# A change to a kernel

A Trainium2 kernel in Tile. Each change is traced through the code before it is run; then its result is given, and at the end why.

## The inputs

From the reference program:

~~~python
D_MODEL = 1024
BATCH = 1
SEQ = 256
DEPTH = 2
N_MIXERS = 2
N_LAYERS_A = (DEPTH + 1) // 2
N_LAYERS_B = DEPTH // 2
A_HEADS = 16
A_HEAD_DIM = D_MODEL // A_HEADS
A_GROUPS = ((128, 1), (512, 4), (2048, 16))
A_N_GROUPS = len(A_GROUPS)
A_PAD = A_GROUPS[-1][0]
Q_BLOCK = 128
B_INNER = 2 * D_MODEL
B_HEADS = 4
B_HEAD_DIM = B_INNER // B_HEADS
B_CONV = 4
B_QKV_BLOCK = 4
B_CHUNK = 128
D_FF = 4 * D_MODEL
PLE_DIM = 256
EPS = 1e-6
NEG_INF = -1e30
kernel_name = 'hybrid_dilated_attn_mlstm_trunk'
_first_inputs = setup_inputs
~~~

The reference program's inputs, by name, type and shape:

~~~text
x: float32 [1, 256, 1024]
p: float32 [2, 1, 256, 256]
a_norm: float32 [1, 1024]
a_w_qkv: float32 [1, 1024, 9216]
a_q_gain: float32 [1, 3, 64]
a_k_gain: float32 [1, 3, 64]
a_w_o: float32 [1, 1024, 1024]
b_norm: float32 [1, 1024]
b_w_up: float32 [1, 1024, 4096]
b_conv_w: float32 [1, 4, 2048]
b_conv_b: float32 [1, 2048]
b_w_q: float32 [1, 512, 4, 4]
b_w_k: float32 [1, 512, 4, 4]
b_w_v: float32 [1, 512, 4, 4]
b_w_gate: float32 [1, 6144, 8]
b_b_gate: float32 [1, 8]
b_h_gain: float32 [1, 2048]
b_skip: float32 [1, 2048]
b_w_down: float32 [1, 2048, 1024]
mlp_norm: float32 [2, 1024]
mlp_w1: float32 [2, 1024, 4096]
mlp_w2: float32 [2, 4096, 1024]
ple_norm: float32 [2, 1024]
ple_w_gate: float32 [2, 1024, 1024]
ple_w_proj: float32 [2, 256, 1024]
~~~

## The kernel

This version passes the check below. Parts that the changes do not touch are left out, as marked.

~~~python
from contextlib import ExitStack
import numpy as np
import concourse.bass as bass
import concourse.bacc as bacc
import concourse.tile as tile
from concourse import mybir
from concourse.bass_utils import run_bass_kernel_spmd
F32 = mybir.dt.float32
F32R = mybir.dt.float32r
I32 = mybir.dt.int32
AF = mybir.ActivationFunctionType
ALU = mybir.AluOpType
AX = mybir.AxisListType
PSUM = bass.MemoryType.PSUM
D, S, P = 1024, 256, 128
KT = D // P
FF = 4 * D
NI = 2 * D
H, HD = 16, 64
GROUPS = ((128, 1), (512, 4), (2048, 16))
BH = 4
EPS = 1e-6
BIG = 1e30
RSQRT_MAGIC = 1597463007.0
UC = 2048
HU = 512
SC = 384
PI = np.array([16 * c + 4 * b + a for a in range(4) for b in range(4) for c in range(16)])
def _blocks(no, ks, singles=0):
    n = no - singles
    os = [(o, o + 1) for o in range(0, n, 2)] + [(o,) for o in range(n, no)]
    return [(b, list(ks)) for b in os]
def _qkv():
    out = []
    for qt in range(4):
        out += [(qt, ("qk", g)) for g in range(3)] + [(qt, ("v", 0))]
        if qt % 2 == 0:
            out.append((qt, ("v", 2)))
    return out
def _tiles(blocks):
    return [(o, k) for b, ks in blocks for k in ks for o in b]
B_PROJ = _blocks(8, range(2))
B_WOA = _blocks(8, range(6))
B_WOB = _blocks(8, range(6, 8), 2)
B_W1 = _blocks(32, range(8))
B_W2 = _blocks(8, range(32), 8)
B_GATE = _blocks(8, range(8), 2)
B_XM = _blocks(16, range(8))
B_Z = _blocks(4, range(8))
B_WD = (_blocks(8, range(8)), _blocks(8, range(8), 2))
SEQ = {}
UNITS = []
def _add(name, n):
    SEQ[name] = len(UNITS)
    UNITS.extend([name] * n)
# ... lines 56 to 63 left out
CORE = (("z0", 2), ("z1", 2), ("z2", 2), ("z3", 2), ("wd0", 4), ("proj1", 1), ("wd1", 4))
# ... lines 65 to 69 left out
NU = len(UNITS)
PCOL = {}
# ... lines 72 to 76 left out
NP = _pc
RCOL = {"wkr": (0, 256), "g0": (256, 512), "g1": (768, 512), "g2": (1280, 512)}
NR = 1792
CCOL = {"tri": (0, 128), "mA": (128, 256), "m32": (384, 32)}
NC_ = 416
# ... lines 82 to 97 left out
def build(tc, a):
    nc = tc.nc
    ctx = ExitStack()
    with ctx:
        _build(ctx, tc, nc, a)
def _build(ctx, tc, nc, a):
    def pool(n, b=1, c=ctx, **k):
        if "space" not in k:
            k["reuse_waits"] = "tile"
        return c.enter_context(tc.tile_pool(name=n, bufs=b, **k))
    base = pool("base")
    rawp, hip, lop = pool("raw", 3), pool("hi", 3 * UC // HU), pool("lo", 3 * UC // HU)
    psa = pool("psa", 3, space=PSUM)
# ... lines 111 to 114 left out
    dve = nc.vector
    mm = nc.tensor.matmul
    raw, hi, lo = {}, {}, {}
    def dma(u):
        if u < NU:
            raw[u] = rawp.tile([P, UC], F32, name="raw")
            nc.sync.dma_start(raw[u], a["w"][u])
    def split(u, c, back=None):
        if u >= NU:
            return
        n = u, c * 512 // HU
        if c * 512 % HU == 0:
            hi[n] = hip.tile([P, HU], F32R, name="hi")
            lo[n] = lop.tile([P, HU], F32R, name="lo")
        s = slice(c * 512, c * 512 + 512)
        d = slice(c * 512 % HU, c * 512 % HU + 512)
        with tc.high_priority(offset=-(BACK if back is None else back)):
            act(hi[n][:, d], raw[u][:, s], AF.Copy)
            dve.tensor_tensor(lo[n][:, d], raw[u][:, s], hi[n][:, d], op=ALU.subtract)
    def weights(u, c, w):
        n, c = (u, c // HU), c % HU
        return hi[n][:, c:c + w], lo[n][:, c:c + w]
    CH = 512
    WARM = 9
    BACK = 100
    LQ, LS, LD = 7, 11, 4
    fill = {}
    clock = [0]
    ahead = [7]
    lead = [LQ]
    LV = 6
    LT = 3
    PX = 30
    SA = 2
    SB = 6
    DF = 3
    GT, HS, HO = (4, 6, 7), (6, 12, 18, 24), (0, 2, 5, 7)
    ST0 = 3.5
    ST1 = 1
    TQ = 4
    TA = (12, 7)
    def at(slot, f, *args):
        fill.setdefault(slot, []).append((f, args))
    def open_slot():
        u, c = divmod(clock[0], 4)
        while ahead[0] < clock[0] + lead[0]:
            ahead[0] += 1
            split(*divmod(ahead[0], 4))
        if c == 0:
            dma(u + LD)
        return u, c
    def close_slot():
        for f, args in fill.pop(clock[0], []):
            f(*args)
        clock[0] += 1
    xctx0 = ExitStack()
    x = pool("x0", c=xctx0, side="right").tile([P, KT, S], F32, name="x")
    prm = base.tile([P, NP], F32, name="prm")
    ident = base.tile([P, P], F32, name="ident")
    ones = base.tile([P, P], F32, name="ones")
    dve.memset(ones, 1.0)
    nc.sync.dma_start(prm, a["prm"])
    for u in range(2):
        raw[u] = rawp.tile([P, UC], F32, name="raw")
# ... lines 179 to 183 left out
    first = base.tile([P, 1], F32, name="first")
    act(first, ones[:, 0:1], AF.Exp)
    warm = psm.tile([P, 512], F32, name="sm")
    for _ in range(WARM):
        mm(warm[:, 0:128], ones, ones, start=True, stop=True)
    def pr(n):
        o, w = PCOL[n]
        return prm[:, o:o + w]
    hA = [base.tile([P, KT, S], F32R, name=f"h{n}") for n in "hl"]
    sqp = pool("sq", 2)
    class Stats:
        def __init__(self):
            self.n = 0
        def add(self, xp):
            t = sqp.tile([P, 512], F32, name="sqa" if self.n == 0 else "sqt", bufs=1)
            act(t, xp.rearrange("p a b -> p (a b)"), AF.Square)
            if self.n == 0:
                self.acc = t
            else:
                dve.tensor_tensor(self.acc, self.acc, t, op=ALU.add)
            self.n += 1
        def total(self):
            self.s = sqp.tile([P, S], F32, name="ssum", bufs=1)
            dve.tensor_tensor(self.s, self.acc[:, 0:256], self.acc[:, 256:512], op=ALU.add)
            self.ps = psm.tile([P, 512], F32, name="sm")
            for b in range(2):
                mm(self.ps[:, 256 + b:257 + b], self.s[:, b * P:(b + 1) * P], ones[:, 0:1], start=True, stop=True)
        def ms_eps(self):
            v = sqp.tile([P, 2], F32, name="v")
            dve.tensor_scalar(v, self.ps[:, 256:258], 1.0 / D, EPS, op0=ALU.mult, op1=ALU.add)
            return v
    def rsqrt(y, v, shape):
        t = sqp.tile(shape, F32, name="rt")
        dve.tensor_scalar(y.bitcast(I32), v.bitcast(I32), -0.5, RSQRT_MAGIC, op0=ALU.mult, op1=ALU.add)
        for _ in range(3):
            dve.tensor_tensor(t, y, y, op=ALU.mult)
            dve.scalar_tensor_tensor(t, t, -0.5, v, op0=ALU.mult, op1=ALU.mult)
            dve.scalar_tensor_tensor(y, t, 1.5, y, op0=ALU.add, op1=ALU.mult)
    def spread(ps, col, out):
        dg = sqp.tile([P, 2, P], F32, name="dg", bufs=1)
        for b in range(2):
            dve.tensor_scalar(dg[:, b], ident, col[:, b:b + 1], None, op0=ALU.mult)
        for b in range(2):
            mm(ps[:, b * P:(b + 1) * P], ones, dg[:, b], start=True, stop=True)
        act(out, ps[:, 0:256], AF.Copy)
    def scaled(h, k, xk, g):
        act(h[0][:, k], xk, AF.Copy, scale=g[:, k:k + 1])
        dve.scalar_tensor_tensor(h[1][:, k], xk, g[:, k:k + 1], h[0][:, k], op0=ALU.mult, op1=ALU.subtract)
    def rstd_rows(st, power):
        rb = sqp.tile([P, S], F32, name="rb")
        def finish():
            v = st.ms_eps()
            r = sqp.tile([P, 2], F32, name="r")
            if power == 2:
                dve.reciprocal(r, v)
            else:
                rsqrt(r, v, [P, 2])
            spread(st.ps, r, rb)
        at(clock[0] + SA, st.total)
        at(clock[0] + SB, finish)
        return rb
    def stream(blocks, rhs, done, defer=0):
        i = 0
        for os, ks in blocks:
            n = len(os)
            acc = psa.tile([P, n, S], F32, name="acc")
            for k in ks:
                for q, o in enumerate(os):
                    if i % 4 == 0:
                        u, c = open_slot()
                    wh, wl = weights(u, (i % 16) * P, P)
                    h, l = rhs(k)
                    first, last = k == ks[0] and q == 0, k == ks[-1]
                    mm(acc[:, q], wh, h, start=first, stop=False, skip_group_check=n > 1)
                    mm(acc[:, q], wh, l, start=False, stop=False, skip_group_check=n > 1)
                    mm(acc[:, q], wl, h, start=False, stop=last, skip_group_check=n > 1)
                    if last and q == n - 1:
                        if defer and i < 16:
                            at(clock[0] + defer, done, os, acc)
                        else:
                            done(os, acc)
                    if i % 4 == 3:
                        close_slot()
                    i += 1
    def from_h(h):
        return lambda k: (h[0][:, k], h[1][:, k])
    actx = ExitStack()
    atp = pool("attn", c=actx)
    nd = atp.tile([P, 2, SC], F32, name="nd")
# ... lines 273 to 276 left out
    for j in range(4):
        for k in (2 * j, 2 * j + 1):
            scaled(hA, k, x[:, k], pr("gA"))
        split(0, j, 0)
    for j in range(4):
        split(1, j, 0)
    for j in range(4):
        st.add(x[:, 2 * j:2 * j + 2])
    hW = [atp.tile([P, KT, P], F32R, name=f"hW{n}") for n in "hl"]
    epsx = atp.tile([P, 2], F32, name="epsx")
    rx = atp.tile([P, 4], F32, name="rx")
    kg = atp.tile([P, 3], F32, name="kg")
    kgain = atp.tile([P, 3, 8], F32, name="kgain")
# ... lines 290 to 292 left out
    def first_stats():
        st.total()
        sw = atp.tile([P, P], F32, name="sw")
        dve.tensor_copy(sw[:, 0:64], st.s[:, 192:256])
        dve.tensor_copy(sw[:, 64:128], st.s[:, 0:64])
        for n, t in ((2, st.s[:, 64:192]), (3, sw)):
            mm(st.ps[:, 256 + n:257 + n], t, ones[:, 0:1], start=True, stop=True)
        v = atp.tile([P, 4], F32, name="v4")
        dve.tensor_scalar(v, st.ps[:, 256:260], 1.0 / D, EPS, op0=ALU.mult, op1=ALU.add)
        dve.tensor_scalar(epsx, v[:, 0:2], EPS, None, op0=ALU.mult)
        rsqrt(rx, v, [P, 4])
    def wrap():
        for n in range(2):
            act(hW[n][:, :, 0:64], hA[n][:, :, 192:256], AF.Copy)
            act(hW[n][:, :, 64:128], hA[n][:, :, 0:64], AF.Copy)
    at(0, first_stats)
    at(8, wrap)
    pj = base.tile([P, KT, S], F32, name="pj")
    rep = pj.rearrange("p a b -> p (a b)")[:, 0:NR]
    mcomp = base.tile([P, 16, 4], F32, name="mcomp")
    wgX = base.tile([P, 16, 8], F32, name="wgX")
    wgM = base.tile([P, 16, 8], F32, name="wgM")
    def small_products():
        nc.sync.dma_start(rep, a["rep"])
        wq, wk, wv = (pr(n).rearrange("p (k j) -> p k j", j=4) for n in ("wq", "wk", "wv"))
        t2 = atp.tile([P, 16, 8], F32, name="t2")
        def contract(out, w, name, n, add=None):
            o, c = RCOL[name]
            r = rep[:, o:o + c].rearrange("p (k n j) -> p k n j", n=n, j=4)
            t = atp.tile([P, 16, 8, 4], F32, name="ct")[:, :, :n]
            for k in range(0, 16, 8):
                nc.gpsimd.tensor_tensor(t[:, k:k + 8], w[:, k:k + 8, None, :].to_broadcast([P, 8, n, 4]),
                                        r[:, k:k + 8], op=ALU.mult)
            for j in range(2):
                nc.gpsimd.tensor_tensor(t[:, :, :, j], t[:, :, :, j], t[:, :, :, j + 2], op=ALU.add)
            nc.gpsimd.tensor_tensor(out, t[:, :, :, 0], t[:, :, :, 1], op=ALU.add)
            if add is not None:
                nc.gpsimd.tensor_tensor(add, add, out, op=ALU.add)
        for n, c in enumerate(((mcomp, wq, "wkr", 4), (wgX, wq, "g0", 8), (t2, wk, "g1", 8, wgX), (wgM, wv, "g2", 8))):
            at(clock[0] + 4 * n + 1, contract, *c)
    at(44, small_products)
    oT = [atp.tile([P, KT, S], F32R, name=f"oT{n}") for n in "hl"]
    QT, KTt, VT = {}, {}, {}
    STAT = {}
    def qk_stats(b, acc):
        sq = atp.tile([P, 8, HD], F32, name="sqh")
        act(sq, acc.rearrange("p (h d) -> p h d", d=HD), AF.Square)
        if b == 0:
            STAT["ss"] = atp.tile([P, 2, 8], F32, name="ss", bufs=2)
        dve.tensor_reduce(STAT["ss"][:, b], sq, axis=AX.X, op=ALU.add)
    def qk_norm(accs):
        v = atp.tile([P, 2, 8], F32, name="vqk", bufs=2)
        dve.scalar_tensor_tensor(v, STAT["ss"], 1.0 / HD, epsx[:, :, None].to_broadcast([P, 2, 8]), op0=ALU.mult, op1=ALU.add)
        f = atp.tile([P, 2, 8], F32, name="fqk", bufs=2)
        rsqrt(f, v, [P, 2, 8])
        n = atp.tile([P, 2, 512], F32, name="nqk")
        for b in range(2):
            dve.tensor_tensor(n[:, b].rearrange("p (h d) -> p h d", d=HD), accs[b].rearrange("p (h d) -> p h d", d=HD),
                              f[:, b, :, None].to_broadcast([P, 8, HD]), op=ALU.mult)
        return n
    def qk_turn(qt, g, ty, n):
        ps = pst.tile([P, 2, S], F32, name="tp")
# ... lines 355 to 357 left out
        t = [atp.tile([P, 2, S], F32R if g == 0 else F32, name=f"t{ty}{g}{n}", bufs=2) for n in ("hl" if g == 0 else "h")]
# ... lines 359 to 370 left out
    def v_tile(qt, g):
        n, c = (0, 2) if g == 0 else (1, 4)
        if (qt, n) not in VT:
            VT[qt, n] = atp.tile([P, c, 256], F32, name=f"v{n}", bufs=1 + n)
        return VT[qt, n]
    def v_out(qt, g, b, acc):
        vt = v_tile(qt, g)
        if g == 0:
            act(vt[:, b], acc, AF.Copy, scale=rx[:, b:b + 1])
            return
        c = 2 * b + (g == 2)
        n = b + 2 * (g == 2)
        for r, c4 in ((slice(0, 64), c), (slice(64, 128), (c + 1) % 4)):
            act(vt[r, c4], acc[r], AF.Copy, scale=rx[r, n:n + 1])
    def qkv_block(qt, what, g):
        u0 = clock[0] // 4
        accs = []
        for i in range(8):
            open_slot()
            for j in (2 * i, 2 * i + 1):
                b, k = divmod(j, 8)
                if k == 0:
                    pl, nm = (pss, "sc") if qt == 0 and g == 0 and what == "qk" and b == 0 else (psa, "acc")
                    accs.append(pl.tile([P, 512], F32, name=nm))
                wh, wl = weights(u0 + k // 4, k % 4 * 512, 512)
                if (what, g) == ("v", 2):
                    hh, hl = (t[:, k] for t in hW) if b else (t[:, k, 64:192] for t in hA)
                else:
                    hh, hl = (t[:, k, b * P:(b + 1) * P] for t in hA)
                mm(accs[b], hh, wh, start=(k == 0), stop=False)
                mm(accs[b], hh, wl, start=False, stop=False)
                mm(accs[b], hl, wh, start=False, stop=(k == 7))
# ... lines 403 to 416 left out
    INST = {}
    def scores(qt, i):
# ... lines 419 to 421 left out
        two = [(slice(r * HD, r * HD + HD), pss.tile([P, 512], F32, name="sc")[:, 0:SC]) for r in range(2)]
        for q, k, first, last in ((qh, kh, True, False), (qh, kl, False, False), (ql, kh, False, True)):
# ... lines 424 to 432 left out
        for r in range(2):
            j, ps = 2 * pair + r, two[r][1]
            sc = atp.tile([P, SC], F32, name="scs", bufs=2)
            m = atp.tile([P, 4], F32, name="m", bufs=8)
# ... lines 437 to 441 left out
    def turn(qt, i):
        pe, m = INST[qt, i]
        dve.reciprocal(m[:, 3:4], m[:, 2:3])
        dve.tensor_scalar(pe, pe, m[:, 3:4], None, op0=ALU.mult)
        ps = pst.tile([P, 2, S], F32, name="tp")
        psf = ps.rearrange("p a b -> p (a b)")[:, 0:SC]
        for k in range(3):
            nc.tensor.transpose(psf[:, k * P:(k + 1) * P], pe[:, k * P:(k + 1) * P], ident)
        pt = atp.tile([P, SC], F32, name="pt", bufs=4)
        act(pt, psf, AF.Copy)
        INST[qt, i] = pt
    OS = {}
    def values(qt, i):
        pair, b = divmod(i, 2)
        if i == 0:
            OS[qt] = psm.tile([P, 2, S], F32, name="sm")
# ... lines 458 to 469 left out
    def heads_done(qt):
        k = slice(2 * qt, 2 * qt + 2)
        act(oT[0][:, k], OS[qt], AF.Copy)
        dve.tensor_tensor(oT[1][:, k], OS[qt], oT[0][:, k], op=ALU.subtract)
    def attend(qt, t0, step):
        for i in range(4):
            at(t0 + int((2 * i + 1) * step) + LV, values, qt, i)
        for i in range(4):
            for r in range(2):
                at(t0 + int((2 * i + r) * step) + LT, turn, qt, 4 * (i // 2) + 2 * r + i % 2)
        for i in range(4):
            at(t0 + int(2 * i * step), scores, qt, i)
        at(t0 + int(7 * step) + LV + 1, heads_done, qt)
    for qt, (what, g) in _qkv():
# ... lines 484 to 486 left out
    lead[0] = LS
    def proj(layer, p, tags):
        ptile = p.tile([P, 2, S], F32, name="pT", tag=tags[0])
        nc.sync.dma_start(ptile, a["p"][layer])
        ph = [p.tile([P, 2, S], F32R, name=f"pT{n}", tag=tags[n]) for n in (1, 2)]
        def prep():
            act(ph[0], ptile, AF.Copy)
            dve.tensor_tensor(ph[1], ptile, ph[0], op=ALU.subtract)
        return prep, ph
    prep, ph = proj(0, atp, ("n0", "n1", "sqh"))
    prep()
    def span(os):
        return slice(os[0], os[-1] + 1)
    def proj_done(os, acc):
        act(pj[:, span(os)], acc, AF.Copy)
    stream(B_PROJ, from_h(ph), proj_done)
    def add_x(os, acc):
        with tc.high_priority(offset=PX):
            dve.tensor_tensor(x[:, span(os)], x[:, span(os)], acc, op=ALU.add)
    stream(B_WOA, from_h(oT), add_x)
    def next_h(os, h, g, stats, xx):
        for k in os:
            scaled(h, k, xx[:, k], pr(g))
        if os[-1] % 2:
            stats.add(xx[:, os[-1] - 1:os[-1] + 1])
    mst = Stats()
    def wob_done(os, acc):
        add_x(os, acc)
        next_h(os, hA, "gM0", mst, x)
    stream(B_WOB, from_h(oT), wob_done)
    actx.close()
    def mlp(layer, xx, h1, mst, hid, tmp, h2, g2, gst):
        def mid(os, acc):
            u = tmp.tile([P, 2, S], F32, name="u", bufs=2)
            act(u, acc, AF.Relu)
            s = tmp.tile([P, 2, S], F32, name="s", bufs=2)
            dve.tensor_tensor(s, u, u, op=ALU.mult)
            act(hid[0][:, span(os)], u, AF.Square)
            dve.tensor_tensor(hid[1][:, span(os)], s, hid[0][:, span(os)], op=ALU.subtract)
        r2 = rstd_rows(mst, 2)
        stream(B_W1, from_h(h1), mid)
        def fin(os, acc):
            t = tmp.tile([P, 2, S], F32, name="u", bufs=2)[:, 0]
            o = os[0]
            dve.tensor_tensor(t, acc[:, 0], r2, op=ALU.mult)
            dve.tensor_tensor(xx[:, o], xx[:, o], t, op=ALU.add)
            next_h(os, h2, g2, gst, xx)
        stream(B_W2, from_h(hid), fin)
    def gate(layer, h2, gst, tmp, finish):
        rb = rstd_rows(gst, 1)
        def done(os, acc):
            n = len(os)
            t = tmp.tile([P, 2, S], F32, name="u", bufs=2)[:, 0:n]
            dve.tensor_tensor(t, acc, rb[:, None, :].to_broadcast([P, n, S]), op=ALU.mult)
            g = tmp.tile([P, 2, S], F32, name="s", bufs=2)[:, 0:n]
            act(g, t, AF.Sigmoid)
            dve.tensor_tensor(t, g, pj[:, span(os)], op=ALU.mult)
            finish(os, t)
        stream(B_GATE, from_h(h2), done, DF)
    mctx = ExitStack()
    mp = pool("mlp0", c=mctx)
    hid = [mp.tile([P, 32, S], F32R, name=f"hid{n}") for n in "hl"]
    hgp = pool("hG", c=xctx0, side="right")
    hG = [hgp.tile([P, KT, S], F32R, name=f"hG{n}") for n in "hl"]
    gst = Stats()
    mlp(0, x, hA, mst, hid, mp, hG, "gP0", gst)
    mctx.close()
    xp1 = pool("x1")
    xn = xp1.tile([P, KT, S], F32, name="xn")
    hB = [xp1.tile([P, KT, S], F32R, name=f"hB{n}") for n in "hl"]
    mctx = ExitStack()
    mp = pool("gate0", c=mctx)
    ust = Stats()
    def finish0(os, t):
        for k, o in enumerate(os):
            dve.tensor_tensor(xn[:, o].rearrange("p (c b a) -> p a b c", c=16, b=4, a=4),
                              x[:, o].rearrange("p (a b c) -> p a b c", a=4, b=4, c=16),
                              t[:, k].rearrange("p (a b c) -> p a b c", a=4, b=4, c=16), op=ALU.add)
        next_h(os, hA, "gB", ust, xn)
    gate(0, hG, gst, mp, finish0)
    mctx.close()
    xctx0.close()
# ... lines 569 to 571 left out
    cst = lp.tile([P, NC_], F32, name="cst")
    nc.sync.dma_start(cst, a["cst"])
    def cs(n):
        o, w = CCOL[n]
        return cst[:, o:o + w]
    xc = lp.tile([P, 16, S], F32, name="xc")
    V = lp.tile([P, 2, 16, 136], F32, name="V")
    SM = [lp.tile([P, 400], F32, name=f"S{h}") for h in range(4)]
    xctx = ExitStack()
    xp_ = pool("lstm_x", c=xctx)
# ... lines 582 to 584 left out
    urb = [rstd_rows(ust, 1)]
    U = {}
    def block_diag(k):
        bm = xp_.tile([P, P], F32, name="bm", bufs=4)
        bv = xp_.tile([P, 136], F32, name="bv", bufs=4)
        for t, w in ((bm, mcomp), (bv, wvc)):
            nc.gpsimd.tensor_tensor(t[:, 0:128].rearrange("p (n j) -> p n j", j=4),
                                    m32[:, :, None].to_broadcast([P, 32, 4]),
                                    w[:, k, None, :].to_broadcast([P, 32, 4]), op=ALU.mult)
        nc.gpsimd.tensor_copy(bv[:, 128:136], wgM[:, k])
        return bm, bv
    def v_proj(k, xm, bv):
        ps = pst.tile([P, 2, S], F32, name="tp")
        for b in range(2):
            mm(ps[:, b, 0:136], xm[:, k % 2, b * P:(b + 1) * P], bv, start=True, stop=True)
        act(V[:, :, k], ps[:, :, 0:136], AF.Copy)
    def u_proj(j, bms):
        h, kk = divmod(2 * j, 4)
        if kk == 0:
            U[h] = xp_.tile([P, 4, 264], F32, name="ut", bufs=2)
            nc.gpsimd.tensor_copy(U[h][:, :, 256:264], wgX[:, 4 * h:4 * h + 4])
        ps = pst.tile([P, 2, S], F32, name="tp")
        for i in range(2):
            mm(ps[:, i], bms[i], xc[:, 2 * j + i], start=True, stop=True)
        act(U[h][:, kk:kk + 2, 0:256], ps, AF.Copy)
    gacc = lp.tile([P, 2, 8], F32, name="gacc")
    def s_mat(h):
        ps = pss.tile([P, 512], F32, name="sc")
        for k in range(4):
            mm(ps[:, 0:264], xc[:, 4 * h + k, 0:128], U[h][:, k, :], start=(k == 0), stop=(k == 3))
        for k in range(4):
            mm(ps[:, 264:400], xc[:, 4 * h + k, 128:256], U[h][:, k, 128:264], start=(k == 0), stop=(k == 3))
        act(SM[h], ps[:, 0:400], AF.Copy)
        with tc.high_priority(offset=-200):
            for k in range(4 * h, 4 * h + 4):
                act(xc[:, k], xc[:, k], AF.Copy, scale=pr("sk")[:, k:k + 1])
        for b, c in ((0, 256), (1, 392)):
            dve.tensor_tensor(gacc[:, b], SM[h][:, c:c + 8], pr("bg") if h == 0 else gacc[:, b], op=ALU.add)
    def xm_done(os, acc):
        o = os[0]
        j = o // 2
        xm = xp_.tile([P, 2, S], F32, name="xm", bufs=3)
        dve.tensor_tensor(xm, acc, urb[0][:, None, :].to_broadcast([P, 2, S]), op=ALU.mult)
        y = xp_.tile([P, 2, S], F32, name="y", bufs=2)
        for i in range(2):
            act(y[:, i], xm[:, i], AF.Identity, scale=cw[:, o + i, 3:4], bias=pr("cb")[:, o + i:o + i + 1])
        for s in range(1, 4):
            for i in range(2):
                dve.scalar_tensor_tensor(y[:, i, s:], xm[:, i, :S - s], cw[:, o + i, 3 - s:4 - s], y[:, i, s:],
                                         op0=ALU.mult, op1=ALU.add)
        act(xc[:, o:o + 2], y, AF.Silu)
        bds = [block_diag(o + i) for i in range(2)]
        t = clock[0]
        at(t + 2, v_proj, o, xm, bds[0][1])
        at(t + 2, v_proj, o + 1, xm, bds[1][1])
        at(t + 4, u_proj, j, [b[0] for b in bds])
        if j % 2:
            at(t + 6, s_mat, j // 2)
    stream(B_XM, from_h(hA), xm_done, DF)
    gates = lp.tile([P, 2, 8], F32, name="gates")
    ai = lp.tile([P, 2, 4], F32, name="ai")
    em = lp.tile([P, 2, 4], F32, name="em")
    Mrow = lp.tile([4, S], F32, name="Mrow")
    gt = lambda n: lp.tile([P, 2, 4], F32, name=n)
    SMALL = {}
    def gates_a():
        vg = lp.tile([P, 2, 8], F32, name="vg")
# ... lines 652 to 657 left out
        act(e, af, AF.Exp, scale=-1.0)
# ... lines 659 to 670 left out
    def gates_b():
        lf = SMALL["lf"]
        ps = psm.tile([P, 512], F32, name="sm")
        mm(ps[:, 0:4], cs("tri"), lf[:, 0], start=True, stop=True)
        mm(ps[:, 4:8], ones, lf[:, 0], start=True, stop=False)
        mm(ps[:, 4:8], cs("tri"), lf[:, 1], start=False, stop=True)
        bs = gt("bs")
        dve.tensor_copy(bs.rearrange("p b h -> p (b h)"), ps[:, 0:8])
        dve.tensor_tensor(ai, gates[:, :, 0:4], bs, op=ALU.subtract)
        SMALL["bs"], SMALL["ps"] = bs, ps
    def gates_c():
        ps = SMALL["ps"]
        for b in range(2):
            nc.tensor.transpose(ps[0:4, 16 + b * P:16 + (b + 1) * P], ai[:, b], ident)
        arow = lp.tile([4, S], F32, name="arow")
        dve.tensor_copy(arow, ps[0:4, 16:16 + S])
        dve.tensor_tensor_scan(Mrow, arow, arow, -3e38, ALU.max, ALU.max)
    def gates_d():
        ps = SMALL["ps"]
        for b in range(2):
            nc.tensor.transpose(ps[:, 300 + 4 * b:304 + 4 * b], Mrow[:, b * P:(b + 1) * P], ident[0:4, 0:4])
        mt = gt("mt")
        dve.tensor_tensor(mt.rearrange("p b h -> p (b h)"), ps[:, 300:308],
                          SMALL["bs"].rearrange("p b h -> p (b h)"), op=ALU.add)
        act(em, mt, AF.Exp, scale=-1.0)
    at(clock[0] + 6, gates_a)
    SZ, HEAD = {}, {}
    zp = None
    def decay(h):
        ps = pst.tile([P, 2, S], F32, name="tp")
        mm(ps[:, 0], ident[0:4, h:h + 1].to_broadcast([4, P]), Mrow, start=True, stop=True)
        w = zp.tile([P, 384], F32, name="w", bufs=2)
# ... lines 703 to 707 left out
        p = zp.tile([P, 384], F32, name="p", bufs=2)
# ... lines 709 to 712 left out
    def memory(h):
        p = HEAD[h]["p"]
        sm = psm.tile([P, 512], F32, name="sm")
# ... lines 716 to 719 left out
        ss = None
        for j in range(2):
            ps = pss.tile([P, 512], F32, name="sc")
# ... lines 723 to 727 left out
            t = zp.tile([P, 512], F32, name=f"nsq{j}")
            act(t, ps, AF.Square)
            if j == 0:
                ss = t
            else:
                dve.tensor_tensor(ss, ss, t, op=ALU.add)
        s1 = zp.tile([P, S], F32, name="s1")
        dve.tensor_tensor(s1, ss[:, 0:256], ss[:, 256:512], op=ALU.add)
        HEAD[h].update(sm=sm, nums=nums, s1=s1)
    def factor(h):
# ... lines 738 to 740 left out
        dd, v, f = (zp.tile([P, 2], F32, name=n) for n in ("dd", "vv", "ff"))
# ... lines 742 to 746 left out
        fb = zp.tile([P, S], F32, name="fb")
        spread(sm, f, fb)
        HEAD[h]["fb"] = fb
    def merge(h):
        fb, nums = HEAD[h]["fb"], HEAD[h]["nums"]
        o = [t[:, h % 2 * 4:h % 2 * 4 + 4] for t in (hA if h > 1 else hB)]
        for j in range(2):
            t = zp.tile([P, 2, S], F32, name="mt", bufs=2)
            for i in range(2):
                k = 4 * h + 2 * j + i
                act(t[:, i], nums[j][:, i * S:(i + 1) * S], AF.Copy, scale=pr("hg")[:, k:k + 1])
            dve.tensor_tensor(t, t, fb[:, None, :].to_broadcast([P, 2, S]), op=ALU.mult)
            dve.tensor_tensor(t, t, xc[:, 4 * h + 2 * j:4 * h + 2 * j + 2], op=ALU.add)
            dve.tensor_tensor(t, t, SZ[h][:, 2 * j:2 * j + 2], op=ALU.mult)
            act(o[0][:, 2 * j:2 * j + 2], t, AF.Copy)
            dve.tensor_tensor(o[1][:, 2 * j:2 * j + 2], t, o[0][:, 2 * j:2 * j + 2], op=ALU.subtract)
    def z_units(h, pool_):
        sz = SZ[h] = pool_.tile([P, 4, S], F32, name="sz", bufs=2 if h else 1)
        def done(os, acc):
            t = pool_.tile([P, 2, S], F32, name="zt", bufs=1)
            dve.tensor_tensor(t, acc, urb[0][:, None, :].to_broadcast([P, 2, S]), op=ALU.mult)
            act(sz[:, span(os)], t, AF.Silu)
        stream(B_Z, from_h(hA), done)
    mst = Stats()
    def down(n):
        def done(os, acc):
            add_x(os, acc)
            if n == 1:
                next_h(os, hB, "gM1", mst, x)
        stream(B_WD[n], from_h(hA if n else hB), done)
    def close_x():
        nonlocal zp
        xctx.close()
        zp = pool("lstm_z", c=lctx)
    for part, _ in CORE:
# ... lines 782 to 795 left out
        elif part == "proj1":
            prep, ph = proj(1, zp, ("nsq0", "nsq1", "zt"))
            prep()
            stream(B_PROJ, from_h(ph), proj_done)
# ... lines 800 to 803 left out
    mp = pool("mlp1", c=mctx)
    hid = [mp.tile([P, 32, S], F32R, name=f"hid{n}") for n in "hl"]
    gst = Stats()
    mlp(1, x, hB, mst, hid, mp, hA, "gP1", gst)
    def finish1(os, t):
        dve.tensor_tensor(t, x[:, span(os)], t, op=ALU.add)
        nc.sync.dma_start(a["out"][:, span(os)], t)
# ... lines 811 to 813 left out
def _pack(w, tiles):
    t = [w[k * P:(k + 1) * P, o * P:(o + 1) * P] for o, k in tiles]
    t = np.stack(t, 1).reshape(P, -1, UC)
    return [t[:, i] for i in range(t.shape[1])]
def _feat(v):
    return np.ascontiguousarray(v.reshape(-1, P).T)
def _layout(i):
    qkv = i["a_w_qkv"][0].reshape(KT, P, 3, 3, 4, 256)
    units = []
    for qt, (what, g) in _qkv():
# ... lines 824 to 859 left out
    def blk(v):
        return v[0].reshape(16, P, 4).transpose(1, 0, 2).reshape(P, 64)
# ... lines 862 to 864 left out
    par = {
# ... lines 866 to 868 left out
        "qg": np.tile(i["a_q_gain"][0].T, (2, 1)), "kg": np.tile(i["a_k_gain"][0].T, (2, 1)),
        "isl": 2.0 ** ((2 * np.arange(8)[None] + np.arange(P)[:, None] // HD + 1) * 8.0 / H),
        "bg": np.tile(i["b_b_gate"][0][None], (P, 1)),
# ... lines 872 to 882 left out
def kernel(**inputs):
    arrays = _layout({k: np.asarray(v) for k, v in inputs.items()})
    nc = bacc.Bacc("TRN2", target_bir_lowering=False, num_devices=1)
    aps = {k: nc.dram_tensor(k, v.shape, F32, kind="ExternalInput").ap() for k, v in arrays.items()}
    aps["out"] = nc.dram_tensor("out", (P, KT, S), F32, kind="ExternalOutput").ap()
    with tile.TileContext(nc) as tc:
        build(tc, aps)
    r = run_bass_kernel_spmd(nc, [arrays], core_ids=[0])
    o = np.asarray(r.results[0]["out"])
    return np.ascontiguousarray(o.transpose(2, 1, 0).reshape(1, S, D))
~~~

## The check

Each version is built for the chip and then run in the instruction-level simulator with its race detector on. The run must end, and the outputs must be finite and agree with the reference within bounds. A version can fail by a data race, a semaphore race, a deadlock, NaN or inf, wrong values, a read of memory that it has not written, or a refusal by the build. The simulator fills memory that was never written with NaN and refuses most reads of bytes that still belong to an earlier tile. Tile gives a tile its slot at its first write; tiles of one tag take their slots in the order in which the code first writes them, while other ready work may be reordered; a deadlock over slots is found when the kernel is built.

## Change 1, to the kernel above

~~~diff
--- before.py
+++ after.py
@@ -23,13 +23,14 @@
 BIG = 1e30
 RSQRT_MAGIC = 1597463007.0
 UC = 2048
-HU = 512
+HU = 1024
 SC = 384
 PI = np.array([16 * c + 4 * b + a for a in range(4) for b in range(4) for c in range(16)])
-def _blocks(no, ks, singles=0):
-    n = no - singles
-    os = [(o, o + 1) for o in range(0, n, 2)] + [(o,) for o in range(n, no)]
+def _blocks(no, ks, first=2):
+    os = [tuple(range(first))] + [(o,) for o in range(first, no)]
     return [(b, list(ks)) for b in os]
+def _pairs(no, ks):
+    return [((o, o + 1), list(ks)) for o in range(0, no, 2)]
 def _qkv():
     out = []
     for qt in range(4):
@@ -39,15 +40,15 @@
     return out
 def _tiles(blocks):
     return [(o, k) for b, ks in blocks for k in ks for o in b]
-B_PROJ = _blocks(8, range(2))
+B_PROJ = _pairs(8, range(2))
 B_WOA = _blocks(8, range(6))
-B_WOB = _blocks(8, range(6, 8), 2)
+B_WOB = _blocks(8, range(6, 8))
 B_W1 = _blocks(32, range(8))
-B_W2 = _blocks(8, range(32), 8)
-B_GATE = _blocks(8, range(8), 2)
+B_W2 = _blocks(8, range(32), 1)
+B_GATE = _blocks(8, range(8))
 B_XM = _blocks(16, range(8))
-B_Z = _blocks(4, range(8))
-B_WD = (_blocks(8, range(8)), _blocks(8, range(8), 2))
+B_Z = _blocks(4, range(8), 1)
+B_WD = (_blocks(8, range(8)), _blocks(8, range(8)))
 SEQ = {}
 UNITS = []
 def _add(name, n):
@@ -114,33 +115,35 @@
     act = nc.scalar.activation
     dve = nc.vector
     mm = nc.tensor.matmul
+    BACK = 100
     raw, hi, lo = {}, {}, {}
     def dma(u):
         if u < NU:
             raw[u] = rawp.tile([P, UC], F32, name="raw")
             nc.sync.dma_start(raw[u], a["w"][u])
-    def split(u, c, back=None):
+    def split(u, c, n=2, back=BACK):
         if u >= NU:
             return
-        n = u, c * 512 // HU
+        t = u, c * 512 // HU
         if c * 512 % HU == 0:
-            hi[n] = hip.tile([P, HU], F32R, name="hi")
-            lo[n] = lop.tile([P, HU], F32R, name="lo")
-        s = slice(c * 512, c * 512 + 512)
-        d = slice(c * 512 % HU, c * 512 % HU + 512)
-        with tc.high_priority(offset=-(BACK if back is None else back)):
-            act(hi[n][:, d], raw[u][:, s], AF.Copy)
-            dve.tensor_tensor(lo[n][:, d], raw[u][:, s], hi[n][:, d], op=ALU.subtract)
+            hi[t] = hip.tile([P, HU], F32R, name="hi")
+            lo[t] = lop.tile([P, HU], F32R, name="lo")
+        s = slice(c * 512, (c + n) * 512)
+        d = slice(c * 512 % HU, c * 512 % HU + n * 512)
+        with tc.high_priority(offset=-back):
+            act(hi[t][:, d], raw[u][:, s], AF.Copy)
+            dve.tensor_tensor(lo[t][:, d], raw[u][:, s], hi[t][:, d], op=ALU.subtract)
+    def parts(p, name, *shape, **k):
+        t = p.tile([P, 2, *shape], F32R, name=name, **k)
+        return [t, t[:, 0], t[:, 1]]
     def weights(u, c, w):
         n, c = (u, c // HU), c % HU
         return hi[n][:, c:c + w], lo[n][:, c:c + w]
-    CH = 512
     WARM = 9
-    BACK = 100
-    LQ, LS, LD = 7, 11, 4
+    LQ, LS, LD = 6, 10, 4
     fill = {}
     clock = [0]
-    ahead = [7]
+    ahead = [6]
     lead = [LQ]
     LV = 6
     LT = 3
@@ -157,8 +160,8 @@
         fill.setdefault(slot, []).append((f, args))
     def open_slot():
         u, c = divmod(clock[0], 4)
-        while ahead[0] < clock[0] + lead[0]:
-            ahead[0] += 1
+        while ahead[0] + 2 <= clock[0] + lead[0]:
+            ahead[0] += 2
             split(*divmod(ahead[0], 4))
         if c == 0:
             dma(u + LD)
@@ -189,7 +192,7 @@
     def pr(n):
         o, w = PCOL[n]
         return prm[:, o:o + w]
-    hA = [base.tile([P, KT, S], F32R, name=f"h{n}") for n in "hl"]
+    hA = parts(base, "h", KT, S)
     sqp = pool("sq", 2)
     class Stats:
         def __init__(self):
@@ -227,8 +230,8 @@
             mm(ps[:, b * P:(b + 1) * P], ones, dg[:, b], start=True, stop=True)
         act(out, ps[:, 0:256], AF.Copy)
     def scaled(h, k, xk, g):
-        act(h[0][:, k], xk, AF.Copy, scale=g[:, k:k + 1])
-        dve.scalar_tensor_tensor(h[1][:, k], xk, g[:, k:k + 1], h[0][:, k], op0=ALU.mult, op1=ALU.subtract)
+        act(h[1][:, k], xk, AF.Copy, scale=g[:, k:k + 1])
+        dve.scalar_tensor_tensor(h[2][:, k], xk, g[:, k:k + 1], h[1][:, k], op0=ALU.mult, op1=ALU.subtract)
     def rstd_rows(st, power):
         rb = sqp.tile([P, S], F32, name="rb")
         def finish():
@@ -242,31 +245,47 @@
         at(clock[0] + SA, st.total)
         at(clock[0] + SB, finish)
         return rb
-    def stream(blocks, rhs, done, defer=0):
+    def stream(blocks, h, done, defer=0):
         i = 0
         for os, ks in blocks:
-            n = len(os)
-            acc = psa.tile([P, n, S], F32, name="acc")
+            accs = [psa.tile([P, 2, S], F32, name="acc") for _ in os]
             for k in ks:
                 for q, o in enumerate(os):
                     if i % 4 == 0:
                         u, c = open_slot()
                     wh, wl = weights(u, (i % 16) * P, P)
-                    h, l = rhs(k)
-                    first, last = k == ks[0] and q == 0, k == ks[-1]
-                    mm(acc[:, q], wh, h, start=first, stop=False, skip_group_check=n > 1)
-                    mm(acc[:, q], wh, l, start=False, stop=False, skip_group_check=n > 1)
-                    mm(acc[:, q], wl, h, start=False, stop=last, skip_group_check=n > 1)
-                    if last and q == n - 1:
+                    acc, first, last = accs[q], k == ks[0], k == ks[-1]
+                    mm(acc.rearrange("p a b -> p (a b)"), wh, h[0][:, :, k], start=first, stop=False, skip_group_check=True)
+                    mm(acc[:, 0], wl, h[1][:, k], start=False, stop=last, skip_group_check=True)
+                    if last:
                         if defer and i < 16:
-                            at(clock[0] + defer, done, os, acc)
+                            at(clock[0] + defer, done, o, acc)
                         else:
-                            done(os, acc)
+                            done(o, acc)
                     if i % 4 == 3:
                         close_slot()
                     i += 1
-    def from_h(h):
-        return lambda k: (h[0][:, k], h[1][:, k])
+    def stream_pairs(blocks, h, done):
+        i = 0
+        for os, ks in blocks:
+            acc = psa.tile([P, 2, S], F32, name="acc")
+            for k in ks:
+                for q, o in enumerate(os):
+                    if i % 4 == 0:
+                        u, c = open_slot()
+                    wh, wl = weights(u, (i % 16) * P, P)
+                    first, last = k == ks[0] and q == 0, k == ks[-1]
+                    mm(acc[:, q], wh, h[1][:, k], start=first, stop=False, skip_group_check=True)
+                    mm(acc[:, q], wh, h[2][:, k], start=False, stop=False, skip_group_check=True)
+                    mm(acc[:, q], wl, h[1][:, k], start=False, stop=last, skip_group_check=True)
+                    if last and q == 1:
+                        done(os, acc)
+                    if i % 4 == 3:
+                        close_slot()
+                    i += 1
+    def whole(out, acc):
+        act(out, acc[:, 1], AF.Copy)
+        dve.tensor_tensor(out, out, acc[:, 0], op=ALU.add)
     actx = ExitStack()
     atp = pool("attn", c=actx)
     nd = atp.tile([P, 2, SC], F32, name="nd")
@@ -277,9 +296,9 @@
     for j in range(4):
         for k in (2 * j, 2 * j + 1):
             scaled(hA, k, x[:, k], pr("gA"))
-        split(0, j, 0)
+        split(0, j, 1, 0)
     for j in range(4):
-        split(1, j, 0)
+        split(1, j, 1, 0)
     for j in range(4):
         st.add(x[:, 2 * j:2 * j + 2])
     hW = [atp.tile([P, KT, P], F32R, name=f"hW{n}") for n in "hl"]
@@ -303,8 +322,8 @@
         rsqrt(rx, v, [P, 4])
     def wrap():
         for n in range(2):
-            act(hW[n][:, :, 0:64], hA[n][:, :, 192:256], AF.Copy)
-            act(hW[n][:, :, 64:128], hA[n][:, :, 0:64], AF.Copy)
+            act(hW[n][:, :, 0:64], hA[n + 1][:, :, 192:256], AF.Copy)
+            act(hW[n][:, :, 64:128], hA[n + 1][:, :, 0:64], AF.Copy)
     at(0, first_stats)
     at(8, wrap)
     pj = base.tile([P, KT, S], F32, name="pj")
@@ -331,7 +350,7 @@
         for n, c in enumerate(((mcomp, wq, "wkr", 4), (wgX, wq, "g0", 8), (t2, wk, "g1", 8, wgX), (wgM, wv, "g2", 8))):
             at(clock[0] + 4 * n + 1, contract, *c)
     at(44, small_products)
-    oT = [atp.tile([P, KT, S], F32R, name=f"oT{n}") for n in "hl"]
+    oT = parts(atp, "oT", KT, S)
     QT, KTt, VT = {}, {}, {}
     STAT = {}
     def qk_stats(b, acc):
@@ -394,9 +413,9 @@
                     accs.append(pl.tile([P, 512], F32, name=nm))
                 wh, wl = weights(u0 + k // 4, k % 4 * 512, 512)
                 if (what, g) == ("v", 2):
-                    hh, hl = (t[:, k] for t in hW) if b else (t[:, k, 64:192] for t in hA)
+                    hh, hl = (t[:, k] for t in hW) if b else (t[:, k, 64:192] for t in hA[1:])
                 else:
-                    hh, hl = (t[:, k, b * P:(b + 1) * P] for t in hA)
+                    hh, hl = (t[:, k, b * P:(b + 1) * P] for t in hA[1:])
                 mm(accs[b], hh, wh, start=(k == 0), stop=False)
                 mm(accs[b], hh, wl, start=False, stop=False)
                 mm(accs[b], hl, wh, start=False, stop=(k == 7))
@@ -469,8 +488,8 @@
                    skip_group_check=True)
     def heads_done(qt):
         k = slice(2 * qt, 2 * qt + 2)
-        act(oT[0][:, k], OS[qt], AF.Copy)
-        dve.tensor_tensor(oT[1][:, k], OS[qt], oT[0][:, k], op=ALU.subtract)
+        act(oT[1][:, k], OS[qt], AF.Copy)
+        dve.tensor_tensor(oT[2][:, k], OS[qt], oT[1][:, k], op=ALU.subtract)
     def attend(qt, t0, step):
         for i in range(4):
             at(t0 + int((2 * i + 1) * step) + LV, values, qt, i)
@@ -488,81 +507,84 @@
     def proj(layer, p, tags):
         ptile = p.tile([P, 2, S], F32, name="pT", tag=tags[0])
         nc.sync.dma_start(ptile, a["p"][layer])
-        ph = [p.tile([P, 2, S], F32R, name=f"pT{n}", tag=tags[n]) for n in (1, 2)]
+        ph = parts(p, "pTp", 2, S, tag=tags[1])
         def prep():
-            act(ph[0], ptile, AF.Copy)
-            dve.tensor_tensor(ph[1], ptile, ph[0], op=ALU.subtract)
+            act(ph[1], ptile, AF.Copy)
+            dve.tensor_tensor(ph[2], ptile, ph[1], op=ALU.subtract)
         return prep, ph
-    prep, ph = proj(0, atp, ("n0", "n1", "sqh"))
+    prep, ph = proj(0, atp, ("sqh", "nqk"))
     prep()
     def span(os):
         return slice(os[0], os[-1] + 1)
     def proj_done(os, acc):
         act(pj[:, span(os)], acc, AF.Copy)
-    stream(B_PROJ, from_h(ph), proj_done)
-    def add_x(os, acc):
+    stream_pairs(B_PROJ, ph, proj_done)
+    def add_x(o, acc):
         with tc.high_priority(offset=PX):
-            dve.tensor_tensor(x[:, span(os)], x[:, span(os)], acc, op=ALU.add)
-    stream(B_WOA, from_h(oT), add_x)
-    def next_h(os, h, g, stats, xx):
-        for k in os:
-            scaled(h, k, xx[:, k], pr(g))
-        if os[-1] % 2:
-            stats.add(xx[:, os[-1] - 1:os[-1] + 1])
+            for n in range(2):
+                dve.tensor_tensor(x[:, o], x[:, o], acc[:, n], op=ALU.add)
+    stream(B_WOA, oT, add_x)
+    def next_h(k, h, g, stats, xx):
+        scaled(h, k, xx[:, k], pr(g))
+        if k % 2:
+            stats.add(xx[:, k - 1:k + 1])
     mst = Stats()
-    def wob_done(os, acc):
-        add_x(os, acc)
-        next_h(os, hA, "gM0", mst, x)
-    stream(B_WOB, from_h(oT), wob_done)
+    def wob_done(o, acc):
+        add_x(o, acc)
+        next_h(o, hA, "gM0", mst, x)
+    stream(B_WOB, oT, wob_done)
     actx.close()
     def mlp(layer, xx, h1, mst, hid, tmp, h2, g2, gst):
-        def mid(os, acc):
-            u = tmp.tile([P, 2, S], F32, name="u", bufs=2)
-            act(u, acc, AF.Relu)
-            s = tmp.tile([P, 2, S], F32, name="s", bufs=2)
-            dve.tensor_tensor(s, u, u, op=ALU.mult)
-            act(hid[0][:, span(os)], u, AF.Square)
-            dve.tensor_tensor(hid[1][:, span(os)], s, hid[0][:, span(os)], op=ALU.subtract)
+        half = {}
+        def mid(o, acc):
+            if o % 2 == 0:
+                half["u"] = tmp.tile([P, 2, S], F32, name="u", bufs=2)
+            u = half["u"]
+            whole(u[:, o % 2], acc)
+            if o % 2:
+                s = tmp.tile([P, 2, S], F32, name="s", bufs=2)
+                dve.scalar_tensor_tensor(s, u, 0.0, u, op0=ALU.max, op1=ALU.mult)
+                act(hid[1][:, o - 1:o + 1], s, AF.Copy)
+                dve.tensor_tensor(hid[2][:, o - 1:o + 1], s, hid[1][:, o - 1:o + 1], op=ALU.subtract)
         r2 = rstd_rows(mst, 2)
-        stream(B_W1, from_h(h1), mid)
-        def fin(os, acc):
+        stream(B_W1, h1, mid)
+        def fin(o, acc):
             t = tmp.tile([P, 2, S], F32, name="u", bufs=2)[:, 0]
-            o = os[0]
-            dve.tensor_tensor(t, acc[:, 0], r2, op=ALU.mult)
+            whole(t, acc)
+            dve.tensor_tensor(t, t, r2, op=ALU.mult)
             dve.tensor_tensor(xx[:, o], xx[:, o], t, op=ALU.add)
-            next_h(os, h2, g2, gst, xx)
-        stream(B_W2, from_h(hid), fin)
+            next_h(o, h2, g2, gst, xx)
+        stream(B_W2, hid, fin)
     def gate(layer, h2, gst, tmp, finish):
         rb = rstd_rows(gst, 1)
-        def done(os, acc):
-            n = len(os)
-            t = tmp.tile([P, 2, S], F32, name="u", bufs=2)[:, 0:n]
-            dve.tensor_tensor(t, acc, rb[:, None, :].to_broadcast([P, n, S]), op=ALU.mult)
-            g = tmp.tile([P, 2, S], F32, name="s", bufs=2)[:, 0:n]
+        def done(o, acc):
+            t = tmp.tile([P, 2, S], F32, name="u", bufs=2)[:, 0]
+            whole(t, acc)
+            dve.tensor_tensor(t, t, rb, op=ALU.mult)
+            g = tmp.tile([P, 2, S], F32, name="s", bufs=2)[:, 0]
             act(g, t, AF.Sigmoid)
-            dve.tensor_tensor(t, g, pj[:, span(os)], op=ALU.mult)
-            finish(os, t)
-        stream(B_GATE, from_h(h2), done, DF)
+            dve.tensor_tensor(t, g, pj[:, o], op=ALU.mult)
+            finish(o, t)
+        stream(B_GATE, h2, done, DF)
     mctx = ExitStack()
     mp = pool("mlp0", c=mctx)
-    hid = [mp.tile([P, 32, S], F32R, name=f"hid{n}") for n in "hl"]
+    hid = parts(mp, "hid", 32, S)
     hgp = pool("hG", c=xctx0, side="right")
-    hG = [hgp.tile([P, KT, S], F32R, name=f"hG{n}") for n in "hl"]
+    hG = parts(hgp, "hG", KT, S)
     gst = Stats()
     mlp(0, x, hA, mst, hid, mp, hG, "gP0", gst)
     mctx.close()
     xp1 = pool("x1")
     xn = xp1.tile([P, KT, S], F32, name="xn")
-    hB = [xp1.tile([P, KT, S], F32R, name=f"hB{n}") for n in "hl"]
+    hB = parts(xp1, "hB", KT, S)
     mctx = ExitStack()
     mp = pool("gate0", c=mctx)
     ust = Stats()
-    def finish0(os, t):
-        for k, o in enumerate(os):
-            dve.tensor_tensor(xn[:, o].rearrange("p (c b a) -> p a b c", c=16, b=4, a=4),
-                              x[:, o].rearrange("p (a b c) -> p a b c", a=4, b=4, c=16),
-                              t[:, k].rearrange("p (a b c) -> p a b c", a=4, b=4, c=16), op=ALU.add)
-        next_h(os, hA, "gB", ust, xn)
+    def finish0(o, t):
+        dve.tensor_tensor(xn[:, o].rearrange("p (c b a) -> p a b c", c=16, b=4, a=4),
+                          x[:, o].rearrange("p (a b c) -> p a b c", a=4, b=4, c=16),
+                          t.rearrange("p (a b c) -> p a b c", a=4, b=4, c=16), op=ALU.add)
+        next_h(o, hA, "gB", ust, xn)
     gate(0, hG, gst, mp, finish0)
     mctx.close()
     xctx0.close()
@@ -620,11 +642,17 @@
                 act(xc[:, k], xc[:, k], AF.Copy, scale=pr("sk")[:, k:k + 1])
         for b, c in ((0, 256), (1, 392)):
             dve.tensor_tensor(gacc[:, b], SM[h][:, c:c + 8], pr("bg") if h == 0 else gacc[:, b], op=ALU.add)
-    def xm_done(os, acc):
-        o = os[0]
+    XM = {}
+    def xm_done(o, acc):
         j = o // 2
-        xm = xp_.tile([P, 2, S], F32, name="xm", bufs=3)
-        dve.tensor_tensor(xm, acc, urb[0][:, None, :].to_broadcast([P, 2, S]), op=ALU.mult)
+        if o % 2 == 0:
+            XM[j] = xp_.tile([P, 2, S], F32, name="xm", bufs=3)
+        xm = XM[j]
+        whole(xm[:, o % 2], acc)
+        if o % 2 == 0:
+            return
+        o -= 1
+        dve.tensor_tensor(xm, xm, urb[0][:, None, :].to_broadcast([P, 2, S]), op=ALU.mult)
         y = xp_.tile([P, 2, S], F32, name="y", bufs=2)
         for i in range(2):
             act(y[:, i], xm[:, i], AF.Identity, scale=cw[:, o + i, 3:4], bias=pr("cb")[:, o + i:o + i + 1])
@@ -640,7 +668,7 @@
         at(t + 4, u_proj, j, [b[0] for b in bds])
         if j % 2:
             at(t + 6, s_mat, j // 2)
-    stream(B_XM, from_h(hA), xm_done, DF)
+    stream(B_XM, hA, xm_done, DF)
     gates = lp.tile([P, 2, 8], F32, name="gates")
     ai = lp.tile([P, 2, 4], F32, name="ai")
     em = lp.tile([P, 2, 4], F32, name="em")
@@ -717,6 +745,7 @@
         mm(sm[:, 257:258], p[:, 128:256], ones[:, 0:1], start=True, stop=False)
         mm(sm[:, 257:258], p[:, 256:384], ones[:, 0:1], start=False, stop=True)
         nums = []
+        sq = zp.tile([P, 2, 512], F32, name="nsq")
         ss = None
         for j in range(2):
             ps = pss.tile([P, 512], F32, name="sc")
@@ -725,7 +754,7 @@
                 mm(ps[:, i * S:(i + 1) * S], V[:, 0, k, 0:128], p[:, 0:256], start=True, stop=False)
                 mm(ps[:, i * S + 128:(i + 1) * S], V[:, 1, k, 0:128], p[:, 256:384], start=False, stop=True)
             nums.append(ps)
-            t = zp.tile([P, 512], F32, name=f"nsq{j}")
+            t = sq[:, j]
             act(t, ps, AF.Square)
             if j == 0:
                 ss = t
@@ -749,7 +778,7 @@
         HEAD[h]["fb"] = fb
     def merge(h):
         fb, nums = HEAD[h]["fb"], HEAD[h]["nums"]
-        o = [t[:, h % 2 * 4:h % 2 * 4 + 4] for t in (hA if h > 1 else hB)]
+        o = [t[:, h % 2 * 4:h % 2 * 4 + 4] for t in (hA if h > 1 else hB)[1:]]
         for j in range(2):
             t = zp.tile([P, 2, S], F32, name="mt", bufs=2)
             for i in range(2):
@@ -762,18 +791,22 @@
             dve.tensor_tensor(o[1][:, 2 * j:2 * j + 2], t, o[0][:, 2 * j:2 * j + 2], op=ALU.subtract)
     def z_units(h, pool_):
         sz = SZ[h] = pool_.tile([P, 4, S], F32, name="sz", bufs=2 if h else 1)
-        def done(os, acc):
-            t = pool_.tile([P, 2, S], F32, name="zt", bufs=1)
-            dve.tensor_tensor(t, acc, urb[0][:, None, :].to_broadcast([P, 2, S]), op=ALU.mult)
-            act(sz[:, span(os)], t, AF.Silu)
-        stream(B_Z, from_h(hA), done)
+        def done(o, acc):
+            if o % 2 == 0:
+                SZ["t"] = pool_.tile([P, 2, S], F32, name="zt", bufs=1)
+            t = SZ["t"]
+            whole(t[:, o % 2], acc)
+            if o % 2:
+                dve.tensor_tensor(t, t, urb[0][:, None, :].to_broadcast([P, 2, S]), op=ALU.mult)
+                act(sz[:, o - 1:o + 1], t, AF.Silu)
+        stream(B_Z, hA, done)
     mst = Stats()
     def down(n):
-        def done(os, acc):
-            add_x(os, acc)
+        def done(o, acc):
+            add_x(o, acc)
             if n == 1:
-                next_h(os, hB, "gM1", mst, x)
-        stream(B_WD[n], from_h(hA if n else hB), done)
+                next_h(o, hB, "gM1", mst, x)
+        stream(B_WD[n], hA if n else hB, done)
     def close_x():
         nonlocal zp
         xctx.close()
@@ -794,20 +827,20 @@
         elif part[0] == "z":
             z_units(int(part[1]), zp)
         elif part == "proj1":
-            prep, ph = proj(1, zp, ("nsq0", "nsq1", "zt"))
+            prep, ph = proj(1, zp, ("zt", "nsq"))
             prep()
-            stream(B_PROJ, from_h(ph), proj_done)
+            stream_pairs(B_PROJ, ph, proj_done)
         else:
             down(int(part[2]))
     lctx.close()
     mctx = ExitStack()
     mp = pool("mlp1", c=mctx)
-    hid = [mp.tile([P, 32, S], F32R, name=f"hid{n}") for n in "hl"]
+    hid = parts(mp, "hid", 32, S)
     gst = Stats()
     mlp(1, x, hB, mst, hid, mp, hA, "gP1", gst)
-    def finish1(os, t):
-        dve.tensor_tensor(t, x[:, span(os)], t, op=ALU.add)
-        nc.sync.dma_start(a["out"][:, span(os)], t)
+    def finish1(o, t):
+        dve.tensor_tensor(t, x[:, o], t, op=ALU.add)
+        nc.sync.dma_start(a["out"][:, o], t)
     gate(1, hA, gst, mp, finish1)
     mctx.close()
     assert not fill, fill
~~~

### Trace

1. The diff, in order.
 - `HU` goes from 512 to 1024. The `hi` and `lo` pools get 3*2048//1024 = 6 slots of 4 KiB instead of 12 of 2 KiB.
 - `_blocks` now yields one block `(0, …, first-1)`, then singles. `_pairs` keeps the old pairs for `B_PROJ`. `B_GATE`, `B_WOB` and `B_WD[1]` lose their trailing singles argument.
 - `split` converts two chunks per call by default. `LQ, LS` become 6, 10 and `ahead` starts at 6.
 - `parts` builds one `[P, 2, …]` tile, for `hA`, `oT`, `hid`, `hG`, `hB`, `ph`.
 - `stream` takes one `psa` tile per output, uses a 512-wide matmul over both parts plus a 256-wide one, and calls `done` per output.
 - `whole` adds the two PSUM halves. `mid`, `fin`, the gate's `done`, `xm_done` and `z_units` use it.
 - `proj` tags become `sqh`/`nqk` and `zt`/`nsq`. The two `nsq` tiles merge into one.

2. Weight slots. At clock 0, `ahead[0] + 2 <= clock[0] + lead[0]` is 8 <= 6, false. At clock 2 it is 8 <= 8, so chunks 8 and 9 (unit 2, first half) are split. In `qkv_block`, unit u0 half 0 is last read at i = 4 (j = 8, 9; k = 0, 1). The seventh half-tile, (u0+3, 0), is written at relative clock 6, after that read. With `LS` = 10, clock 4u reaches chunk (u+2, 2), which makes six live halves. Clock 4u+2 then reuses half 0 of unit u, whose reads ended in slot 4u+1. This fits.

3. Raw slots. `dma(u + LD)` with three slots takes the place of `raw[u+1]`. At clock 4u, `ahead` is at least 4u+6, so the split of (u+1, 2) has already been written, at the latest in that same `open_slot`. This closes for both leads.

4. Matmul shapes and arithmetic. `h[0][:, :, k]` is [128, 2, 256], that is 512 moving columns, and the output is 512 fp32, one 2 KiB bank. The Trainium skill's PSUM page allows one bank per matmul and has `first_mm` clear the whole bank on the written quadrants. The first matmul covers all 512 columns with `start=first`. Afterwards half 0 collects wh·h + wl·h and half 1 collects wh·l. Each output has its own bank, so interleaving o = 0 and o = 1 clears nothing foreign. Half 1 never gets a `stop`. The skill says `last_mm` has no effect, and `skip_group_check=True` is set.

5. `whole`: ScalarE copies half 1 to SBUF, then VectorE adds half 0. There is one PSUM input per VectorE instruction, which is legal. In `add_x` each of the two adds also has one PSUM input.

6. `mid`: max(u, 0)·u equals relu(u) squared, stored as hi and remainder. `half["u"]` is created on even o and used on odd o, and the order 0, 1, 2, … holds because `B_W1` streams without defer. Tags: `nqk` held 2*512*4 = 4 KiB and `ph` is 2*2*256*4 = 4 KiB. The merged `nsq` is also 4 KiB, and `sqh` and `zt` are 2 KiB, like `ptile`. No growth.

7. Now the deferred streams. `B_GATE = _blocks(8, range(8))` gives (0, 1), (2,), (3,), …. Let c0 be the clock at entry to `gate`.
 - `rstd_rows(gst, 1)` registers `at(clock[0] + SA, st.total)` at c0+2 and `at(clock[0] + SB, finish)` at c0+6.
 - Block (0, 1): i = 0..15, slots c0..c0+3. o = 0 ends at i = 14 and o = 1 at i = 15. Both have i < 16, so both go to c0+3+3 = c0+6, listed after `finish`.
 - Block (2,): i = 16..23, slots c0+4 and c0+5. At i = 23 the test `if defer and i < 16` is false, so `done(o, acc)` runs at once, inside slot c0+5.
 - Block (3,): i = 24..31, ending in slot c0+7.

8. Does `done(2)` find `rb` written? Its body runs `whole(t, acc)` and then `dve.tensor_tensor(t, t, rb, op=ALU.mult)`. The only writer of this `rb` is `spread(st.ps, r, rb)`, in its line `act(out, ps[:, 0:256], AF.Copy)`, called from `finish`. `finish` is called by `close_slot` of slot c0+6. Thus the code issues the read of `rb` one slot before the write. The tile is created by `sqp.tile([P, S], F32, name="rb")`, but it has no slot until its first write, and its bytes are unwritten or belong to an earlier `rb` (such as `r2`). Dependencies follow code order, so no edge makes this read wait for the later write. If anything, the write is ordered after the read.

9. Did the older block shape avoid this? Its block (2, 3) ran i = 16..31 and finished in slot c0+7, after `finish` at c0+6, and block (0, 1) was deferred to c0+6 behind `finish`. The new single (2,) finishes at c0+5 and escapes both guards. `SA`, `SB` and `DF` are not altered by the diff.

10. The same question for `B_XM`, also with `DF`. `xm_done(2)` runs at c0+5, but for even o it only does `whole(xm[:, o % 2], acc)` and returns. `urb[0]` is read at o = 3, in slot c0+7, or by the deferred o = 1 at c0+6 after `finish`. `XM[1]` being made before `XM[0]` is harmless with three slots. In `mlp`, `r2` is read in `fin`, long after `W1`. Only `gate` is struck, on every schedule, and first in `gate(0, …)`.

11. PSUM slots in the same place. `psa` has three slots, held by o = 0, 1, 2 until slot c0+5. The tile of o = 3 is first written at i = 24 in slot c0+6, while the reads of o = 0 and 1 are traced at its close. A release of o = 2 comes from `done(2)`'s `whole`, which does not need `rb`. If that slot is free, o = 3 proceeds, so a deadlock does not follow from the printed lines. How the builder treats a read of a slotless tile could colour the report, but the cause stays the early read.

12. Weighing. Weight slots, raw slots, PSUM accumulation, operand legality and tags hold as far as the printed lines show. The hidden parts (`_layout`, the unit table, the scores code) are not judged. The certain fault is `done(2)` in `gate`, which multiplies by `rb` at c0+5 while its writer comes at c0+6. The forecast is a failure as a read of memory not yet written, with a deadlock or a build refusal over that same read as the lesser possibilities.

Verdict before the run: it reads memory that it has not written, or goes out of bounds (chance of passing: 4 in 100).

### Result

The version read memory that it had not written, or went out of bounds.

~~~text
RuntimeError: Attempt to read data for sbuf tensor rb_4804 (id: 695) accessed memory that's uninitialized
~~~

## Trying a fix

Step 8 found this: `rb_4804` is an `rb` tile of `rstd_rows`, likely `gate`'s, read by `done(2)` inside slot c0+5. The writer must be traced by the close of c0+4, so `SB` must be at most 4. Deferring `done(2)` instead would prolong its `psa` slot.

~~~diff
--- before.py
+++ after.py
@@ -150,5 +150,5 @@
     PX = 30
     SA = 2
-    SB = 6
+    SB = 4
     DF = 3
     GT, HS, HO = (4, 6, 7), (6, 12, 18, 24), (0, 2, 5, 7)
~~~

`finish` now runs at the close of c0+4, after `total` at c0+2 and before `done(2)` in c0+5. The deferred outputs 0 and 1 still come at c0+6, so output 2 releases the `psa` slot that output 3 needs. The statistics are complete before either gate starts. `st.ps` lives a shorter time, and no space total grows. The remaining risk is a later fault that the first one hid, or one in the lines left out. Chance of passing: 85 in 100.

The patched version passed the check.

The run bears out the forecast: with `finish` at c0+4 the check passes, though the patched version was not run on a chip. It cures the fault, as `rb` is now written before `done(2)` reads it. `SB` serves every `rstd_rows` call, so each gives up two slots of matmuls between `total` and the matmuls of `spread`. The test `i < 16` still ignores the block shape. The message does not name the call, but in the printed code only `gate` reads an `rb` before its `finish` is traced.

## Why change 1 failed

The deciding rule is that a tile's write must come before its read in the order in which the code is traced. A later write gives an earlier read nothing to wait for. This comes from the code and the message.

A chip (not run) would multiply by stale SBUF bytes, so it would be harmed.

The trace in hindsight. Steps 7 and 8 decided it, and their slot counts hold on recounting. Step 9 names the old protection correctly, and step 10 rightly clears `xm_done`, whose first read of `urb[0]` comes at c0+6 behind `finish`. The result settles the doubt left in steps 11 and 12: the build went through and the simulator refused the read, so neither a deadlock nor a build refusal came first. Which of the two `gate` calls is meant is not in the message; the first is likely. Step 3 leans a little on left-out lines, those of the initial loads. The patched version passed, so no second fault showed behind the first.

To carry over. When block sizes change under a stream whose callbacks are deferred by a fixed index such as `i < 16`, recompute the slot in which each block ends and compare it with the slot that writes every value the callback reads.
